# A change to a kernel

A Trainium2 kernel in Tile. Each change is traced through the code before it is run; then its result is given, and at the end why.

## The inputs

From the reference program:

~~~python
D_MODEL = 1024
BATCH = 1
SEQ = 1024
DEPTH = 1
HG_HEADS = 4
HG_HEAD_K = 128
HG_HEAD_V = 128
HG_KEY = HG_HEADS * HG_HEAD_K
HG_VAL = HG_HEADS * HG_HEAD_V
GLA_HEADS = 4
GLA_HEAD_K = 64
GLA_HEAD_V = 128
GLA_KEY = GLA_HEADS * GLA_HEAD_K
GLA_VAL = GLA_HEADS * GLA_HEAD_V
GLA_GATE_RANK = 16
GLA_GATE_NORMALIZER = 16.0
MIX_WIDTH = HG_VAL + GLA_VAL
IN_SPLITS = (HG_KEY, HG_KEY, HG_VAL, HG_VAL, GLA_KEY, GLA_KEY, GLA_VAL, GLA_GATE_RANK, GLA_VAL)
IN_WIDTH = sum(IN_SPLITS)
CHUNK = 64
PEER_HEADS = 8
PEER_N_KEYS = 128
PEER_N_EXPERTS = PEER_N_KEYS * PEER_N_KEYS
PEER_QUERY_DIM = 256
PEER_HALF = PEER_QUERY_DIM // 2
PEER_TOPK = 16
PEER_BLOCK = 128
EPS = 1e-6
kernel_name = "hymba_hgrn2_gla_peer_block"
_drawn_inputs = setup_inputs
def setup_inputs(seed: int = 0) -> dict:
    key = jax.random.key(seed)
    ks = jax.random.split(key, 16)
    nrm = jax.random.normal
    L = DEPTH
    return {
        "x": nrm(ks[0], (BATCH, SEQ, D_MODEL), jnp.float32),
        "norm1_g": 1.0 + 0.02 * nrm(ks[1], (L, D_MODEL), jnp.float32),
        "w_in": nrm(ks[2], (L, D_MODEL, IN_WIDTH), jnp.float32) * D_MODEL ** -0.5,
        "hg_lower_logits": 0.1 * nrm(ks[3], (L + 1, HG_KEY), jnp.float32),
        "hg_norm_g": 1.0 + 0.02 * nrm(ks[4], (L, HG_HEAD_V), jnp.float32),
        "gla_w_gate_up": nrm(ks[5], (L, GLA_GATE_RANK, GLA_KEY), jnp.float32) * GLA_GATE_RANK ** -0.5,
        "gla_b_gate": 0.1 * nrm(ks[6], (L, GLA_KEY), jnp.float32),
        "gla_norm_g": 1.0 + 0.02 * nrm(ks[7], (L, GLA_HEAD_V), jnp.float32),
        "w_out": nrm(ks[8], (L, MIX_WIDTH, D_MODEL), jnp.float32) * MIX_WIDTH ** -0.5,
        "norm2_g": 1.0 + 0.02 * nrm(ks[9], (L, D_MODEL), jnp.float32),
        "peer_w_q": nrm(ks[10], (L, D_MODEL, PEER_HEADS * PEER_QUERY_DIM), jnp.float32) * D_MODEL ** -0.5,
        "peer_sub_keys": nrm(ks[11], (L, PEER_HEADS, 2, PEER_N_KEYS, PEER_HALF), jnp.float32) * PEER_HALF ** -0.5,
        "peer_u": nrm(ks[12], (L, PEER_N_EXPERTS, D_MODEL), jnp.float32) * D_MODEL ** -0.5,
        "peer_v": nrm(ks[13], (L, PEER_N_EXPERTS, D_MODEL), jnp.float32) * 0.3,
        "norm_f_g": 1.0 + 0.02 * nrm(ks[14], (D_MODEL,), jnp.float32),
    }
def setup_inputs(seed=0):
    import zlib
    import numpy as np
    out = dict(_drawn_inputs(seed))
    spreads = {}
    factors = {'hg_lower_logits': 5.676,
     'hg_norm_g': 11.675,
     'gla_norm_g': 11.344,
     'norm2_g': 8.583,
     'norm_f_g': 8.249}
    for name, (base, spread) in spreads.items():
        noise = np.random.default_rng([zlib.crc32(name.encode()), seed]).standard_normal(out[name].shape)
        drawn = base * np.exp(spread * noise) if base else spread * noise
        out[name] = __import__('jax').numpy.asarray(drawn.astype(out[name].dtype))
    for name, factor in factors.items():
        out[name] = (out[name] * factor).astype(out[name].dtype)
    return out
~~~

## The kernel

This version passes the check below. Parts that the changes do not touch are left out, as marked.

~~~python
from contextlib import ExitStack
import numpy as np
import concourse.bass as bass
import concourse.tile as tile
from concourse import mybir
F32 = mybir.dt.float32
F32R = mybir.dt.float32r
I32 = mybir.dt.int32
U32 = mybir.dt.uint32
AF = mybir.ActivationFunctionType
OP = mybir.AluOpType
AX = mybir.AxisListType
PSUM = bass.MemoryType.PSUM
DRAM = bass.MemoryType.DRAM
P = 128
T = 1024
D = 1024
KD = D // P
HALF = 512
NL = 7
EPS = 1e-6
C_HQ, C_HF, C_HI, C_HG = 0, 512, 1024, 1536
C_GQ, C_GK, C_GV, C_GL, C_GG = 2048, 2304, 2560, 3072, 3088
# ... lines 24 to 40 left out
def nosync():
    return mybir.DependencyInfo(mybir.DependencyClass.NoSync, mybir.DependencyReason.DATA)
def rms_rstd(nc, pool, ss, n, name):
    ms = pool.tile(list(ss.shape), F32, name=name + "_ms")
    nc.vector.tensor_scalar(ms, ss, 1.0 / n, EPS, OP.mult, OP.add)
    mh = pool.tile(list(ss.shape), F32, name=name + "_mh")
    nc.gpsimd.memset(mh, -0.5)
    rs = pool.tile(list(ss.shape), F32, name=name + "_rs")
    nc.gpsimd.tensor_tensor(rs, ms, mh, OP.pow)
    return rs
def split(nc, hi, lo, src, hi_eng=None):
    if hi_eng is nc.vector:
        nc.vector.tensor_copy(hi, src)
    else:
        nc.scalar.activation(hi, src, AF.Copy)
    return nc.vector.tensor_sub(lo, src, hi.bitcast(F32))
def mm3(nc, out, l, r, start, stop):
    nc.tensor.matmul(out, l[0], r[0], start=start, stop=False)
    nc.tensor.matmul(out, l[0], r[1], start=False, stop=False)
    nc.tensor.matmul(out, l[1], r[0], start=False, stop=stop)
def attn_consts(nc, a, con, tmp):
    rraw = tmp.tile([P, 8 * P], F32, name="rraw")
    nc.sync.dma_start(rraw, a["c_r"])
    rr = con.tile([P, 8 * P], F32R, name="rr")
    nc.vector.tensor_copy(rr, rraw)
    uraw = tmp.tile([P, P], F32, name="uraw")
    nc.sync.dma_start(uraw, a["c_u"])
    ur = con.tile([P, P], F32R, name="ur")
    nc.vector.tensor_copy(ur, uraw)
    mask = con.tile([P, NL, P], I32, name="mask")
    nc.sync.dma_start(mask, a["c_mask"].rearrange("p (l c) -> p l c", l=NL))
    states = [con.tile([P, P], F32, name=f"st{i}") for i in range(6)]
# ... lines 73 to 75 left out
def mid_tiles(pool, i):
    return dict(q=pool.tile([P, 4, HALF], F32, name=f"qT{i}"), gq=pool.tile([P, 2, HALF], F32, name=f"gqT{i}"),
                fg=pool.tile([P, 4, 512], F32, name=f"fg{i}"), gk=pool.tile([P, 4, 256], F32, name=f"gk{i}"),
                gl=pool.tile([32, HALF], F32, name=f"glT{i}"))
def projections(tc, a, ident, mid, v_d, g_d):
    nc = tc.nc
    sigmoids = []
    with ExitStack() as c1:
        xt = c1.enter_context(tc.tile_pool(name="p1_xt", bufs=1, reuse_waits="tile"))
        ws = c1.enter_context(tc.tile_pool(name="p1_w", bufs=2, reuse_waits="tile"))
        cst = c1.enter_context(tc.tile_pool(name="p1_c", bufs=1, reuse_waits="tile"))
        ps = c1.enter_context(tc.tile_pool(name="p1_ps", bufs=4, reuse_waits="tile", space=PSUM))
        pst = c1.enter_context(tc.tile_pool(name="p1_pst", bufs=2, reuse_waits="tile", space=PSUM))
        xh = [xt.tile([P, KD, HALF], F32R, name=f"xh{i}") for i in range(2)]
        xl = [xt.tile([P, KD, HALF], F32R, name=f"xl{i}") for i in range(2)]
        n1 = cst.tile([P, D], F32, name="n1")
        nc.sync.dma_start(n1, a["norm1_g"].partition_broadcast(P).rearrange("p o d -> p (o d)"))
        prep = ExitStack()
        wk = prep.enter_context(tc.tile_pool(name="p1_x", bufs=2, reuse_waits="tile"))
        for ti in range(8):
            xs = wk.tile([P, D], F32, name="xs")
            nc.sync.dma_start(xs, a["x"][0, ti * P:(ti + 1) * P, :])
            xn = wk.tile([P, D], F32, name="xn")
            ss = wk.tile([P, 1], F32, name="ss")
# ... lines 100 to 103 left out
            for kg in range(2):
                tp = pst.tile([P, 4, P], F32, name="tp")
# ... lines 106 to 111 left out
        wk = c1.enter_context(tc.tile_pool(name="p1_wk", bufs=2, reuse_waits="tile"))
        lb0 = cst.tile([P, 2, 512], F32, name="lb0")
        nc.sync.dma_start(lb0, a["hg_lower_logits"].partition_broadcast(P))
        lbm = wk.tile([P, 512], F32, name="lbm")
# ... lines 116 to 121 left out
        lb = cst.tile([P, 512], F32, name="lb")
        nc.vector.tensor_mul(lb, lb0[:, 0], lbm)
        omlb = cst.tile([P, 512], F32, name="omlb")
        nc.vector.tensor_scalar(omlb, lb, -1.0, 1.0, OP.mult, OP.add)
        ng = [cst.tile([P, P], F32, name=f"ng{i}") for i in range(2)]
        nc.sync.dma_start(ng[0], a["hg_norm_g"].partition_broadcast(P).rearrange("p o d -> p (o d)"))
        nc.sync.dma_start(ng[1], a["gla_norm_g"].partition_broadcast(P).rearrange("p o d -> p (o d)"))
        def wload(col, n):
            raw = ws.tile([P, KD, 256], F32, name="w_raw", bufs=1)
            nc.sync.dma_start(raw[:, :, :n], a["w_in"][0, :, col:col + n].rearrange("(k p) n -> p k n", p=P))
            hi = ws.tile([P, KD, 256], F32R, name="w_hi")
            lo = ws.tile([P, KD, 256], F32R, name="w_lo")
            split(nc, hi[:, :, :n], lo[:, :, :n], raw[:, :, :n])
            return hi, lo
        def natural(col, evac):
            hi, lo = wload(col, 256)
            for pair in range(4):
                pt = ps.tile([P, 2, 256], F32, name="pp")
                for s in range(2):
                    hf, c = divmod(pair * 2 + s, 4)
                    cs = slice(c * P, (c + 1) * P)
                    for k in range(KD):
                        mm3(nc, pt[:, s], (xh[hf][:, k, cs], xl[hf][:, k, cs]), (hi[:, k], lo[:, k]),
                            k == 0, k == KD - 1)
                evac(pair // 2, pair % 2 * 2, pt)
        def transposed(col, n, evac):
            hi, lo = wload(col, n)
            for b in range(n // P):
                bs = slice(b * P, (b + 1) * P)
                for hf in range(2):
                    pt = ps.tile([P, HALF], F32, name="pp")
                    for k in range(KD):
                        mm3(nc, pt, (hi[:, k, bs], lo[:, k, bs]), (xh[hf][:, k], xl[hf][:, k]),
                            k == 0, k == KD - 1)
                    evac(b, hf, pt)
        def sigm(pt):
            sg = wk.tile([P, 512], F32, name="sg")
            sigmoids.append(nc.scalar.activation(sg, pt, AF.Sigmoid))
            return sg
        def flat(t):
            return t.rearrange("p a b -> p (a b)")
        for j in range(2):
            def ev(hf, c, pt, j=j):
                cols = slice(j * 256, j * 256 + 256)
                sg = sigm(flat(pt)).rearrange("p (a b) -> p a b", a=2)
                nc.gpsimd.tensor_mul(sg, sg, omlb[:, cols].unsqueeze(1).to_broadcast([P, 2, 256]))
                nc.vector.scalar_tensor_tensor(mid[hf]['fg'][:, c:c + 2, cols], sg, 1e-18,
                                               lb[:, cols].unsqueeze(1).to_broadcast([P, 2, 256]),
                                               OP.max, OP.add)
            natural(C_HF + j * 256, ev)
        for j in range(2):
            def ev(b, hf, pt, j=j):
                sg = sigm(pt)
                nc.vector.tensor_mul(mid[hf]['q'][:, j * 2 + b], sg, pt)
            transposed(C_HQ + j * 256, 256, ev)
        for m, base in enumerate((C_HG, C_GG)):
            for j in range(2):
                def ev(hf, c, pt, j=j, m=m):
                    sg = sigm(flat(pt))
                    gt = wk.tile([P, 2, 2, P], F32, name="gt")
                    nc.vector.tensor_mul(gt.rearrange("p a b c -> p (a b c)"), sg, flat(pt))
                    g2 = wk.tile([P, 4, P], F32, name="g2")
                    nc.gpsimd.tensor_mul(g2, gt.rearrange("p a b c -> p (a b) c"),
                                         ng[m].unsqueeze(1).to_broadcast([P, 4, P]))
                    nc.sync.dma_start(g_d[m][hf, :, c:c + 2, j * 256:j * 256 + 256],
                                      g2.rearrange("p (a b) c -> p a (b c)", a=2))
                natural(base + j * 256, ev)
        for m, base in enumerate((C_HI, C_GV)):
            for j in range(2):
                def ev(hf, c, pt, j=j, m=m):
                    vt = wk.tile([P, 2, 256], F32, name="vt")
                    nc.vector.tensor_copy(vt, pt)
                    nc.sync.dma_start(v_d[m][hf, :, c:c + 2, j * 256:j * 256 + 256], vt)
                natural(base + j * 256, ev)
        def ev(hf, c, pt):
            nc.vector.tensor_copy(mid[hf]['gk'][:, c:c + 2], pt)
        natural(C_GK, ev)
        def ev(b, hf, pt):
            nc.vector.tensor_scalar(mid[hf]['gq'][:, b], pt, 0.125, None, OP.mult)
        transposed(C_GQ, 256, ev)
        def ev(b, hf, pt):
            nc.gpsimd.memset(mid[hf]['gl'], 1.0)
            nc.vector.tensor_copy(mid[hf]['gl'][0:16], pt[0:16])
        transposed(C_GL, 128, ev)
    return sigmoids
def out_proj(tc, a, ident, half, mt_d, h_dram, hn_dram, hnT):
    nc = tc.nc
    with ExitStack() as c4:
        wo = c4.enter_context(tc.tile_pool(name="p4_wo", bufs=1, reuse_waits="tile"))
        wk = c4.enter_context(tc.tile_pool(name="p4_wk", bufs=2, reuse_waits="tile"))
        ps = c4.enter_context(tc.tile_pool(name="p4_ps", bufs=4, space=PSUM, reuse_waits="tile"))
        pst = c4.enter_context(tc.tile_pool(name="p4_pst", bufs=2, space=PSUM, reuse_waits="tile"))
        mh = wo.tile([P, KD, HALF], F32R, name="mh")
        ml = wo.tile([P, KD, HALF], F32R, name="ml")
        for k in range(KD):
            mt = wk.tile([P, HALF], F32, name="mt")
            nc.sync.dma_start(mt, mt_d[k])
            split(nc, mh[:, k], ml[:, k], mt)
        hs = [wo.tile([P, D], F32, name=f"h{c}") for c in range(4)]
# ... lines 221 to 223 left out
        n2 = wo.tile([P, D], F32, name="n2")
        nc.sync.dma_start(n2, a["norm2_g"].partition_broadcast(P).rearrange("p o d -> p (o d)"))
        def transposed(c, hn):
            for kg in range(2):
                tp = pst.tile([P, 4, P], F32, name="tp")
                for k in range(4):
                    kk = kg * 4 + k
                    nc.tensor.transpose(tp[:, k], hn[:, kk * P:(kk + 1) * P], ident)
                ks, cs = slice(kg * 4, kg * 4 + 4), slice(c * P, (c + 1) * P)
                split(nc, hnT[0][:, ks, cs], hnT[1][:, ks, cs], tp)
        late = None
        for j in range(2):
            js = slice(j * HALF, (j + 1) * HALF)
            wp = []
            for q in range(4):
                raw = wk.tile([P, 2, HALF], F32, name="wo_r")
                nc.sync.dma_start(raw, a["w_out"][0, q * 256:(q + 1) * 256, js].rearrange("(k p) n -> p k n", p=P))
                wh = wk.tile([P, 2, HALF], F32R, name="wo_h", bufs=5)
                wl = wk.tile([P, 2, HALF], F32R, name="wo_l", bufs=5)
                split(nc, wh, wl, raw)
                wp += [(wh[:, 0], wl[:, 0]), (wh[:, 1], wl[:, 1])]
            for c in range(4):
                cs = slice(c * P, (c + 1) * P)
                pt = ps.tile([P, HALF], F32, name="po")
# ... lines 248 to 253 left out
                if j:
                    t0 = half * HALF + c * P
                    nc.sync.dma_start(h_dram[t0:t0 + P, :], hs[c])
                    ss = wk.tile([P, 1], F32, name="ss")
                    hn = wk.tile([P, D], F32, name="hn")
# ... lines 259 to 264 left out
        yield Work(span=OPS)
        transposed(*late)
def attention(tc, ident, cs, half, m, wgu, v_d, g_d, mt_d, banks):
    nc = tc.nc
    with ExitStack() as c3:
        ep = c3.enter_context(tc.tile_pool(name="p2_e", bufs=2, reuse_waits="tile"))
        sp = c3.enter_context(tc.tile_pool(name="p2_s", bufs=2, reuse_waits="tile"))
        lp = c3.enter_context(tc.tile_pool(name="p2_l", bufs=1, reuse_waits="tile"))
        ps_m = c3.enter_context(tc.tile_pool(name="p2_psm", bufs=banks[0], space=PSUM, reuse_waits="tile"))
        ps_g = c3.enter_context(tc.tile_pool(name="p2_psg", bufs=banks[1], space=PSUM, reuse_waits="tile"))
        ps = c3.enter_context(tc.tile_pool(name="p2_ps", bufs=banks[2], space=PSUM, reuse_waits="tile"))
# ... lines 276 to 301 left out
class Recurrence:
    def __init__(self, k0, kind, hf, gate_src, qT, kn, wgu, v_d, g_d, states, mt_d):
        self.__dict__.update(k0)
        self.kind, self.hf, self.src, self.qT, self.kn, self.wgu = kind, hf, gate_src, qT, kn, wgu
        self.v_d, self.g_d, self.states, self.mt_d = v_d, g_d, states, mt_d
        self.W = 512 if kind == "h" else 256
        self.nblk = self.W // P
        self.esc = 1.0 if kind == "h" else 1.0 / 16.0
        self.heads = ((slice(0, P), 0),) if kind == "h" else ((slice(0, 64), 0), (slice(64, P), 1))
        self.nh = len(self.heads)
        self.lfh, self.lfl, self.kdec, self.ready = [None] * 4, [None] * 4, None, {}
    def gates(self, c):
        nc, W = self.nc, self.W
        if c == 0:
            self.kdec = self.lp.tile([P, 4, W], F32, name="kdec" + self.kind)
        lf = self.sp.tile([P, 512], F32, name="lf")[:, :W]
# ... lines 318 to 320 left out
        else:
            zp = self.ps.tile([P, 512], F32, name="pm")[:, :W]
            nc.tensor.matmul(zp, self.src[0:17, c * P:(c + 1) * P], self.wgu[0:17, :], start=True, stop=True)
            az = self.sp.tile([P, 256], F32, name="az")
# ... lines 325 to 328 left out
        lfh = self.lfh[c] = self.lp.tile([P, W], F32R, name=f"lfh{self.kind}{c}")
        lfl = self.lfl[c] = self.lp.tile([P, W], F32R, name=f"lfl{self.kind}{c}")
        split(nc, lfh, lfl, lf)
        kp = self.ps.tile([P, 512], F32, name="pm")[:, :W]
# ... lines 333 to 336 left out
    def decays(self, b):
# ... lines 338 to 340 left out
        def begin():
            d["vt"] = self.lp.tile([P, 4, 256], F32, name="vt", bufs=2)[:, :, :nh * P]
            nc.sync.dma_start(d["vt"], self.v_d[self.hf, :, :, b * nh * P:(b + 1) * nh * P])
            d["e"] = self.ep.tile([P, 4, 8, P], F32, name="e")
            kp = self.ps.tile([P, 4, P], F32, name="pm")
            for c in range(4):
                nc.tensor.transpose(kp[:, c], self.kn[:, c, bs], self.ident)
            d["kT"] = self.sp.tile([P, 4, P], F32, name="kT")
            nc.scalar.activation(d["kT"], kp, AF.Copy)
        def decay(q, c):
            mp = self.ps_m.tile([P, 4, P], F32, name="mp")
            rs = self.rr[:, q * 512:(q + 1) * 512]
            nc.tensor.matmul(mp.rearrange("p a b -> p (a b)"), self.lfh[c][:, bs], rs, start=True, stop=False)
            nc.tensor.matmul(mp.rearrange("p a b -> p (a b)"), self.lfl[c][:, bs], rs, start=False, stop=True)
            nc.scalar.activation(d["e"][:, c, q * 4:(q + 1) * 4], mp, AF.Exp, scale=self.esc)
        def level(l):
            m = 1 << l
            def half(t, s):
                return t.rearrange("p c (n s m) -> p c n s m", s=2, m=m)[:, :, :, s]
            for src, s in ((d["kT"], 0), (q4, 1)):
                ev, sv = half(d["e"][:, :, l], s), half(src, s)
                nc.vector.tensor_mul(ev, ev, sv)
        def states():
            dc = self.sp.tile([P, 4], F32, name="dc")
            nc.vector.tensor_copy(dc, d["e"][:, :, 7, 127])
            nc.vector.tensor_mul(d["e"][:, :, 7], d["e"][:, :, 7], q4)
            pu = [self.ps.tile([P, 4, P], F32, name="pm") for _ in heads]
# ... lines 368 to 371 left out
            sb = d["sb"] = self.sp.tile([P, 4, P], F32, name="sb")
# ... lines 373 to 381 left out
    def head(self, b, hx):
        nc, sp, ps, ps_g = self.nc, self.sp, self.ps, self.ps_g
        rows = self.heads[hx][0]
        d = self.ready[b]
        if hx == 0:
            d["gt"] = self.lp.tile([P, 4, 256], F32, name="gt")[:, :, :self.nh * P]
# ... lines 388 to 391 left out
        st = sp.tile([P, 4, P], F32, name="st")
        gp = ps_g.tile([P, 4, P], F32, name="gp")
# ... lines 394 to 396 left out
        for l in range(NL):
            m = 1 << l
            gp = ps_g.tile([P, 4, P], F32, name="gp")
# ... lines 400 to 403 left out
            def right(t):
                return t.rearrange("p c (n s m) -> p c n s m", s=2, m=m)[:, :, :, 1]
            nc.vector.copy_predicated(right(st), mk, right(gp))
            yield
        op = ps.tile([P, 4, P], F32, name="pm")
# ... lines 409 to 411 left out
        o = sp.tile([P, 4, P], F32, name="o")
        nc.scalar.activation(o, op, AF.Square)
        ss = sp.tile([P, 4], F32, name="oss")
        nc.vector.tensor_reduce(ss, o, AX.X, OP.add)
        rs = rms_rstd(nc, sp, ss, P, "o")
        nc.vector.tensor_mul(o, op, rs.unsqueeze(2).to_broadcast([P, 4, P]))
        nc.gpsimd.tensor_mul(o, o, gt[:, :, vs])
        def late():
            tp = ps.tile([P, 4, P], F32, name="pm")
            for c in range(4):
                nc.tensor.transpose(tp[:, c], o[:, c], self.ident)
            hv = b * self.nh + hx
            mo = sp.tile([P, 4, P], F32, name="mo")
            nc.scalar.activation(mo, tp, AF.Copy)
            dst = self.mt_d[hv if self.kind == "h" else 4 + hv]
            nc.scalar.dma_start(dst.rearrange("p (c t) -> p c t", c=4), mo)
        self.late = late
NH = 8
TOPK = 16
ROWS = (16, 8, 5, 4, 3)
NCAND = sum(ROWS) + 3 * 2 + 8
NEG = -3.3e38
def top16(nc, pool, jobs, n, name):
# ... lines 435 to 437 left out
    for vals, idxs, src in jobs:
        rep = pool.tile([P, n], F32, name=name, bufs=2 * len(jobs))
        nc.vector.match_replace(rep, vals[:, 0:8], src, NEG)
        reps.append(rep)
    for vals, idxs, src in jobs:
        nc.vector.max_index(idxs[:, 0:8], vals[:, 0:8], src)
# ... lines 444 to 447 left out
def scores(tc, a, hnT, sc_dram):
    nc = tc.nc
    with ExitStack() as c1:
        hp = c1.enter_context(tc.tile_pool(name="r_h", bufs=1, reuse_waits="tile"))
        wk = c1.enter_context(tc.tile_pool(name="r_wk", bufs=2, reuse_waits="tile"))
        ps = c1.enter_context(tc.tile_pool(name="r_ps", bufs=2, space=PSUM, reuse_waits="tile"))
        hh, hl = hnT
        sk = hp.tile([P, 16, P], F32, name="sk")
        nc.sync.dma_start(sk, a["c_sk"])
        for h in range(NH):
            raw = wk.tile([P, KD, 256], F32, name="wq_raw", bufs=1)
            nc.sync.dma_start(raw, a["peer_w_q"][0, :, h * 256:(h + 1) * 256].rearrange("(k p) n -> p k n", p=P))
            wh = wk.tile([P, KD, 256], F32R, name="wq_h")
            wl = wk.tile([P, KD, 256], F32R, name="wq_l")
            split(nc, wh, wl, raw)
            so = wk.tile([P, 4, 2, P], F32, name="so", bufs=1)
            for s in range(2):
                qp = ps.tile([P, HALF], F32, name="qp")
                ss = slice(s * P, (s + 1) * P)
                for k in range(KD):
                    mm3(nc, qp, (wh[:, k, ss], wl[:, k, ss]), (hh[:, k], hl[:, k]), k == 0, k == KD - 1)
                qs = wk.tile([P, HALF], F32, name="qs")
                nc.scalar.activation(qs, qp, AF.Copy)
                sp = ps.tile([P, 4, P], F32, name="sp")
                for c in range(4):
                    nc.tensor.matmul(sp[:, c], qs[:, c * P:(c + 1) * P], sk[:, 2 * h + s], start=True, stop=True)
                nc.scalar.activation(so[:, :, s], sp, AF.Copy)
                yield Work(pe=6.3, dve=1.4, span=6.5)
            nc.scalar.dma_start(sc_dram[h], so)
def select(tc, wk, iota, sc_dram, e_out, g_out):
    nc = tc.nc
    ef = wk.tile([P, 4, NH, TOPK], F32, name="ef", bufs=1)
    gn = g_out.rearrange("p c (h k) -> p c h k", h=NH)
    late = []
    iota_b = iota[:, :NCAND].unsqueeze(1).unsqueeze(1).to_broadcast([P, 2, TOPK, NCAND])
    for h in range(NH):
        sc = wk.tile([P, 4, 2, P], F32, name="sc", bufs=3)
        nc.sync.dma_start(sc, sc_dram[h])
        top = wk.tile([P, 4, 2, TOPK], F32, name="top")
        ix = wk.tile([P, 4, 2, TOPK], U32, name="ix")
        for s in range(2):
            top16(nc, wk, [(top[:, c, s], ix[:, c, s], sc[:, c, s]) for c in range(4)], P, "rep")
            if late:
                late.pop(0)()
            yield Work(dve=5, span=5 * SEL)
        ixf = wk.tile([P, 4, 2, TOPK], F32, name="ixf")
        nc.vector.tensor_copy(ixf, ix)
        nc.vector.tensor_scalar(ixf[:, :, 0], ixf[:, :, 0], 128.0, None, OP.mult)
        cand = wk.tile([P, 4, NCAND], F32, name="cand")
        ce = wk.tile([P, 4, NCAND], F32, name="ce")
        for eng, dst, src in ((nc.vector, cand, top), (nc.gpsimd, ce, ixf)):
            off = 0
            for i, n in enumerate(ROWS):
                eng.tensor_add(dst[:, :, off:off + n], src[:, :, 0, i:i + 1].to_broadcast([P, 4, n]),
                               src[:, :, 1, :n])
                off += n
            eng.tensor_add(dst[:, :, off:off + 6].rearrange("p c (a b) -> p c a b", b=2),
                           src[:, :, 0, 5:8].unsqueeze(3).to_broadcast([P, 4, 3, 2]),
                           src[:, :, 1, 0:2].unsqueeze(2).to_broadcast([P, 4, 3, 2]))
            eng.tensor_add(dst[:, :, off + 6:], src[:, :, 0, 8:16], src[:, :, 1, 0:1].to_broadcast([P, 4, 8]))
        best = wk.tile([P, 4, TOPK], F32, name="best")
        pos = wk.tile([P, 4, TOPK], U32, name="pos")
        top16(nc, wk, [(best[:, c], pos[:, c], cand[:, c]) for c in range(4)], NCAND, "rep2")
        yield Work(dve=5, pool=1, span=5 * SEL)
        pf = wk.tile([P, 4, TOPK], F32, name="pf")
        nc.vector.tensor_copy(pf, pos)
        eqs = []
        for c in range(0, 4, 2):
            eq = wk.tile([P, 2, TOPK, NCAND], F32, name="eq")
            nc.vector.tensor_tensor(eq, pf[:, c:c + 2].unsqueeze(3).to_broadcast([P, 2, TOPK, NCAND]), iota_b,
                                    OP.is_equal)
            nc.gpsimd.tensor_mul(eq, eq, ce[:, c:c + 2].unsqueeze(2).to_broadcast([P, 2, TOPK, NCAND]))
            eqs.append(eq)
        sh = wk.tile([P, 4, TOPK], F32, name="sh")
        nc.vector.tensor_sub(sh, best, best[:, :, 0:1].to_broadcast([P, 4, TOPK]))
        nc.scalar.activation(sh, sh, AF.Exp)
        def finish(h=h, eqs=eqs, sh=sh):
            for c, eq in zip((0, 2), eqs):
                nc.vector.tensor_reduce(ef[:, c:c + 2, h], eq, AX.X, OP.add)
            sm = wk.tile([P, 4], F32, name="sm")
            nc.vector.tensor_reduce(sm, sh, AX.X, OP.add)
            nc.vector.reciprocal(sm, sm)
            nc.vector.tensor_mul(gn[:, :, h], sh, sm.unsqueeze(2).to_broadcast([P, 4, TOPK]))
        late.append(finish)
        yield Work(dve=6, pool=7, span=6 * SEL)
    late.pop(0)()
    nc.vector.tensor_copy(e_out, ef.rearrange("p c h k -> p c (h k)"))
class Work:
    def __init__(self, pe=0.0, dve=0.0, pool=0.0, dma=0.0, span=0.0, row=0.0, last=None):
        self.last = last
        self.by = dict(pe=pe, dve=dve, pool=pool, dma=dma, span=span, row=row)
class Weave:
    SLACK = 12.0
    def __init__(self):
        self.t = dict.fromkeys(Work().by, 0.0)
        self.fillers = []
        self.last = None
        self.parts = 0
    def add(self, w):
        self.last = w.last or self.last
        for k, v in w.by.items():
            self.t[k] += v
    def fill(self):
        now = max(self.t.values())
        for k in self.t:
            self.t[k] = max(self.t[k], now - self.SLACK)
        progress = True
        while progress:
            progress = False
            for f in list(self.fillers):
                if f.done:
                    self.fillers.remove(f)
                    continue
                w = next((w for w in f.options if all(self.t[k] + v <= now for k, v in w.by.items() if v)), None)
                if w is not None:
                    f.emit(w)
                    self.add(w)
                    progress = True
    def run(self, stream):
        self.parts = 0
        for w in stream:
            self.parts += 1
            self.add(w)
            self.fill()
    def emit(self, filler):
        w = filler.options[0]
        filler.emit(w)
        self.add(w)
        self.fill()
    def finish(self, filler):
        while not filler.done:
            self.emit(filler)
class ActivationRows:
    def __init__(self, weave, tc, a, pool, hn_dram, e, act, tiles):
        self.weave, self.tc, self.ahead = weave, tc, []
        self.set_pace(PACE[0])
        self.todo = [(c, s) for c in tiles for s in range(P)]
        self.done = False
        self.args = (tc.nc, a, pool, hn_dram, e, act)
        self.total, self.first = len(self.todo), tiles[0]
    def set_pace(self, row):
        self.options = [Work(dve=1.2, pool=1.0, dma=1.6, row=row), Work(pool=2.8, dma=1.6, row=row)]
    def finished(self):
        return (self.total - len(self.todo) - len(self.ahead)) // P
    def emit(self, w):
        nc, a, pool, hn_dram, e, act = self.args
        c, s = self.todo.pop(0)
        if s == 0:
            self.flush(0)
            self.hb = pool.tile([P, D], F32, name="g_hn", bufs=1)
            nc.sync.dma_start(self.hb, hn_dram[c * P:(c + 1) * P, :])
        ut = pool.tile([P, D], F32, name="g_u", bufs=ROW_LAG + 1)
        load = nc.gpsimd.indirect_dma_start(out=ut, out_offset=None, in_=a["c_u_rows"],
                                            in_offset=bass.IndirectOffsetOnAxis(ap=e[:, c, s:s + 1], axis=0))
        if self.weave.last:
            self.tc.add_manual_dep(load.ins, self.weave.last.ins.name, nosync(), reason="pace")
        self.ahead.append((ut, self.hb, c, s, w.by["dve"]))
        self.done = not self.todo
        self.flush(0 if self.done else ROW_LAG)
    def flush(self, keep):
        while len(self.ahead) > keep:
            ut, hb, c, s, on_dve = self.ahead.pop(0)
            nc, dst = self.args[0], self.args[5][:, c - self.first, s:s + 1]
            if on_dve:
                nc.vector.scalar_tensor_tensor(ut, ut, 1.0, hb, OP.mult, OP.mult, accum_out=dst)
            else:
                nc.gpsimd.tensor_mul(ut, ut, hb)
                nc.scalar.activation(ut, ut, AF.Copy, accum_out=dst)
class DenseProducts:
    def __init__(self, tc, a, up, ps, hd):
        self.nc, self.a, self.up, self.ps, self.hd = tc.nc, a, up, ps, hd
        self.args = (tc.nc,)
        self.todo, self.done = [(j, []) for j in range(P)], False
        self.last = self.ahead = None
    def add(self, cols, *ops):
        part = (cols, ops)
        seen = [j for j in range(P) if all(j != t for t, _ in self.todo)]
        for _, parts in self.todo:
            parts.append(part)
        self.todo += [(j, [part]) for j in seen]
    @property
    def options(self):
        pe = sum(5.3 * ops[0].shape[2] / HALF * (3 if len(ops) > 1 else 4) / 3 for _, ops in self.todo[0][1])
        return [Work(pe=pe, dve=U_DVE, dma=1.6 + 0.75 * len(self.todo[0][1]), last=self.last)]
    def prepare(self):
        nc, up = self.nc, self.up
        j, parts = self.todo[0]
        ur = up.tile([P, KD, P], F32, name="ur")
        nc.sync.dma_start(ur, self.a["c_u_t"][j])
        uh = ul = None
        if any(len(ops) > 1 for _, ops in parts):
            uh = up.tile([P, KD, P], F32R, name="uh")
            ul = up.tile([P, KD, P], F32R, name="ul")
            self.last = split(nc, uh, ul, ur)
        return ur, uh, ul
    def emit(self, w):
        nc, up = self.nc, self.up
        ur, uh, ul = self.ahead or self.prepare()
        j, parts = self.todo.pop(0)
        self.ahead = self.prepare() if self.todo else None
        for cols, ops in parts:
            n = ops[0].shape[2]
            hps = self.ps.tile([P, HALF], F32, name="hps")[:, :n]
            for k in range(KD):
                if len(ops) > 1:
                    mm3(nc, hps, (uh[:, k], ul[:, k]), (ops[0][:, k], ops[1][:, k]), k == 0, k == KD - 1)
                else:
                    nc.tensor.matmul(hps, ur[:, k], ops[0][:, k], start=k == 0, stop=k == KD - 1)
            ht = up.tile([P, HALF], F32, name="ht")[:, :n]
            nc.scalar.activation(ht, hps, AF.Copy)
            nc.scalar.dma_start(self.hd[j, :, cols], ht)
        self.done = not self.todo
class Steps:
    def __init__(self, gen, work, ready=lambda n: True):
        self.gen, self.work, self.ready, self.n, self.done = gen, work, ready, 0, False
    @property
    def options(self):
        return [self.work] if self.ready(self.n) else []
    def emit(self, w):
        self.done = next(self.gen, None) is None
        self.n += 1
def scatter_dense(tc, con, wk, ps, e, weights, tiles, gd, nob, lag, act=None):
    nc = tc.nc
    iota = con["iota"].unsqueeze(1).to_broadcast([P, 4, P])
    def cols(t, t0):
        return t[:, t0:t0 + 4].unsqueeze(2).to_broadcast([P, 4, P])
    def place(c, tb, t4, ot, oi, oj):
        pt = ps.tile([P, 4, P], F32, name="tp")
        for q in range(4):
            nc.tensor.matmul(pt[:, q], oi[:, q], oj[:, q], start=True, stop=True)
        nc.scalar.activation(ot[:, :, t4 * 4:t4 * 4 + 4].rearrange("p j t -> p t j"), pt, AF.Copy)
        if t4 == 7:
            nc.scalar.dma_start(gd[:, c * 4 + tb], ot)
    ahead = []
    for c in tiles:
        if act is not None:
            nc.scalar.activation(act[:, c - tiles[0]], act[:, c - tiles[0]], AF.Gelu)
            nc.vector.tensor_mul(weights[:, c], weights[:, c], act[:, c - tiles[0]])
        ints = wk.tile([P, 2, P], I32, name="ints", bufs=1)
        nc.vector.tensor_scalar(ints[:, 0], e[:, c], 7, None, OP.arith_shift_right)
        nc.vector.tensor_scalar(ints[:, 1], e[:, c], 127, None, OP.bitwise_and)
        fl = wk.tile([P, 2, P], F32, name="fl", bufs=1)
        nc.vector.tensor_copy(fl, ints)
        if act is not None:
            yield Work(dve=0.5)
        tp = ps.tile([P, 4, P], F32, name="tp")
        for q, src in enumerate((fl[:, 0], fl[:, 1], weights[:, c])):
            nc.tensor.transpose(tp[:, q], src, con["ident"])
        sm = wk.tile([P, 3, P], F32, name="sm", bufs=1)
        nc.scalar.activation(sm, tp[:, 0:3], AF.Copy)
        if act is not None:
            yield Work(dve=0.5)
        for tb in range(4):
            ot = wk.tile([P, P, 32], F32, name="ot", bufs=nob)
            for t4 in range(8):
                t0 = tb * 32 + t4 * 4
                oi = wk.tile([P, 4, P], F32, name="oi", bufs=lag + 1)
                nc.vector.tensor_tensor(oi, iota, cols(sm[:, 0], t0), OP.is_equal)
                oj = wk.tile([P, 4, P], F32, name="oj", bufs=lag + 1)
                nc.vector.tensor_tensor(oj, iota, cols(sm[:, 1], t0), OP.is_equal)
                nc.gpsimd.tensor_mul(oj, oj, cols(sm[:, 2], t0))
                ahead.append((c, tb, t4, ot, oi, oj))
                if len(ahead) == lag:
                    place(*ahead.pop(0))
                if c == tiles[-1] and tb == 3 and t4 == 7:
                    for late in ahead:
                        place(*late)
                yield Work(pe=0.9, dve=1.2, pool=1, dma=0.7, span=SCD)
def experts(tc, a, acc, gd, hd, tiles_b, tiles_a, groups):
    nc = tc.nc
    tiles = list(tiles_a) + list(tiles_b)
    NT, na = len(tiles), len(tiles_a)
    deep = NT <= 4
    with ExitStack() as c2:
        gp = c2.enter_context(tc.tile_pool(name="d_g", bufs=2, reuse_waits="tile"))
        raw = c2.enter_context(tc.tile_pool(name="d_raw", bufs=4 if deep else 2, reuse_waits="tile"))
        vp = c2.enter_context(tc.tile_pool(name="d_v", bufs=2 * JG if deep else JG + 1, reuse_waits="tile"))
        ps_o = c2.enter_context(tc.tile_pool(name="d_pso", bufs=6, space=PSUM, reuse_waits="tile"))
        v_rows = a["peer_v"][0].rearrange("(i j) d -> j i d", j=P)
        def blocks(t):
            return t.rearrange("p (b t) -> p b t", t=32)
        for jg in groups:
            js = slice(jg * JG, (jg + 1) * JG)
            gt = gp.tile([P, 4 * NT, JG, 32], F32, name="gt")
            for ts, o in ((tiles_a, 0), (tiles_b, na)):
                if ts:
                    nc.sync.dma_start(gt[:, 4 * o:4 * (o + len(ts))], gd[:, 4 * ts[0]:4 * (ts[-1] + 1), js, :])
            ws, vs = [], []
            for jj in range(JG):
                vr = raw.tile([P, D], F32, name="vr")
                nc.sync.dma_start(vr, v_rows[jg * JG + jj])
                if na:
                    ge = gp.tile([P, na * P], F32, name="ge")
                    nc.sync.dma_start(ge, hd[jg * JG + jj])
                    nc.scalar.activation(ge, ge, AF.Gelu)
                    nc.gpsimd.tensor_mul(gt[:, :4 * na, jj], blocks(ge), gt[:, :4 * na, jj])
                vh = vp.tile([P, D], F32R, name="vh")
                vl = vp.tile([P, D], F32R, name="vl")
                split(nc, vh, vl, vr)
                wh = vp.tile([P, NT * P], F32R, name="wh")
                wl = vp.tile([P, NT * P], F32R, name="wl")
                last = split(nc, blocks(wh), blocks(wl), gt[:, :, jj])
                ws.append((wh, wl))
                vs.append((vh, vl))
                yield Work(pe=1.3 * NT, dve=2.0 + 0.5 * NT, pool=1.0, dma=3.0, span=1.3 * NT + 0.2, last=last)
            for c, t in enumerate(tiles):
                cs = slice(c * P, (c + 1) * P)
                for dh in range(2):
                    ds = slice(dh * HALF, (dh + 1) * HALF)
                    op = ps_o.tile([P, HALF], F32, name="op")
                    for jj in range(JG):
                        mm3(nc, op, (ws[jj][0][:, cs], ws[jj][1][:, cs]), (vs[jj][0][:, ds], vs[jj][1][:, ds]),
                            jj == 0, jj == JG - 1)
                    nc.vector.tensor_add(acc[t][:, ds], op, acc[t][:, ds])
def acc_tiles(tc, pool, h_dram, tiles, acc):
    for t in tiles:
        acc[t] = pool.tile([P, D], F32, name=f"acc{t}")
        tc.nc.sync.dma_start(acc[t], h_dram[t * P:(t + 1) * P, :])
def final_norm(tc, a, wk, acc, tiles, out):
    nc = tc.nc
    nf = wk.tile([P, D], F32, name="nf", bufs=1)
    nc.sync.dma_start(nf, a["norm_f_g"].partition_broadcast(P))
    for t in tiles:
        o = wk.tile([P, D], F32, name="o")
        ss = wk.tile([P, 1], F32, name="ss")
        nc.scalar.activation(o, acc[t], AF.Square, accum_out=ss)
        rs = rms_rstd(nc, wk, ss, D, "f")
        nc.vector.scalar_tensor_tensor(o, acc[t], rs, nf, OP.mult, OP.mult)
        nc.sync.dma_start(out[0, t * P:(t + 1) * P, :], o)
    yield Work()
NA = 6
PACE = (8.0, 4.5)
U_DVE = 1.2
SEL = 1.3
SCD = 1.5
LAG = 5
OPS = 4.0
S0 = 1.2
ATT = 2.3
ROW_LAG = 2
X = 18
JG = 4
def block_kernel(tc, a, out):
    nc = tc.nc
    with ExitStack() as ctx:
        dram = ctx.enter_context(tc.tile_pool(name="top_dram", bufs=1, space=DRAM))
        h_dram = dram.tile([T, D], F32, name="h_dram")
        hn_dram = dram.tile([T, D], F32, name="hn_dram")
        v_d = [dram.tile([2, P, 4, 512], F32, name=f"v_d{i}") for i in range(2)]
        g_d = [dram.tile([2, P, 4, 512], F32, name=f"g_d{i}") for i in range(2)]
        mt_d = [dram.tile([KD, P, HALF], F32, name=f"mt_d{i}") for i in range(2)]
        sc_d = [dram.tile([NH, P, 4, 2, P], F32, name=f"sc_d{i}") for i in range(2)]
        gd = dram.tile([P, T // 32, P, 32], F32, name="gd")
        hd = dram.tile([P, P, NA * P], F32, name="hd")
        def left(stack, name, bufs=1, **kw):
            return stack.enter_context(tc.tile_pool(name=name, bufs=bufs, reuse_waits="tile", **kw))
        def right(stack, name, bufs=1):
            return left(stack, name, bufs, side="right")
        def hnT_tiles(p, n):
            return [p.tile([P, KD, n * P], F32R, name=f"hnT_{x}") for x in ("h", "l")]
        cp = left(ctx, "con")
        con = dict(ident=cp.tile([P, P], F32, name="ident"), iota=cp.tile([P, P], F32, name="iota"))
        nc.sync.dma_start(con["ident"], a["c_id"])
        nc.sync.dma_start(con["iota"], a["c_iota"])
        mx = ExitStack()
        mc = left(mx, "mx_con")
        with tc.tile_pool(name="mx_tmp", bufs=1, reuse_waits="tile") as tmp:
            cs = attn_consts(nc, a, mc, tmp)
        wgu = mc.tile([32, 256], F32, name="wgu")
        nc.gpsimd.memset(wgu, 0.0)
        nc.sync.dma_start(wgu[0:16, :], a["gla_w_gate_up"][0])
        nc.sync.dma_start(wgu[16:17, :], a["gla_b_gate"])
        mids, mid = [None, None], [None, None]
        for i in (1, 0):
            mids[i] = mx.enter_context(ExitStack())
            mid[i] = mid_tiles(left(mids[i], f"mid{i}"), i)
        sigmoids = projections(tc, a, con["ident"], mid, v_d, g_d)
        pre = nc.scalar.preload_act_table_set("natural_log_exp_and_others")
        for s in sigmoids:
            tc.add_manual_dep(pre.ins, s.ins.name, nosync(), reason="table order")
        weave = Weave()
        with tc.issue_after(pre.ins):
            weave.run(attention(tc, con["ident"], cs, 0, mid[0], wgu, v_d, g_d, mt_d[0], (3, 2, 3)))
        mids[0].close()
        us = ExitStack()
        hnT = hnT_tiles(right(us, "hnT0"), 4)
        weave.run(out_proj(tc, a, con["ident"], 0, mt_d[0], h_dram, hn_dram, hnT))
        weave.run(scores(tc, a, hnT, sc_d[0]))
        ps_h = left(us, "ps_h", 2, space=PSUM)
        dense = DenseProducts(tc, a, right(us, "u", 2), ps_h, hd)
        dense.add(slice(0, HALF), *hnT)
        weave.fillers.append(dense)
        attn = attention(tc, con["ident"], cs, 1, mid[1], wgu, v_d, g_d, mt_d[1], (2, 2, 2))
        with tc.issue_after(pre.ins):
            weave.run(attn)
        mx.close()
        hnT1 = hnT_tiles(right(us, "hnT1"), 4)
        weave.run(out_proj(tc, a, con["ident"], 1, mt_d[1], h_dram, hn_dram, hnT1))
        rp = left(ctx, "routed")
        e = rp.tile([P, 8, P], I32, name="e")
        g = rp.tile([P, 8, P], F32, name="g")
        act = rp.tile([P, 8 - NA, P], F32, name="act")
        gathered = range(NA, 8)
        us4 = right(us, "hn4")
        with ExitStack() as c1:
            sel = Steps(select(tc, left(c1, "sel0", 2), con["iota"], sc_d[0], e[:, 0:4], g[:, 0:4]),
                        Work(dve=5 * S0, pool=2))
            weave.fillers.append(sel)
            weave.run(scores(tc, a, hnT1, sc_d[1]))
            late = [t[:, :, :(NA - 4) * P] for t in hnT1]
            if NA == 5:
                hn4 = us4.tile([P, KD, P], F32, name="hn4")
                nc.vector.tensor_add(hn4, late[0].bitcast(F32), late[1].bitcast(F32))
                late = [hn4]
            dense.add(slice(HALF, NA * P), *late)
            sel.work = Work(dve=5, pool=2, span=5 * SEL)
            weave.finish(sel)
        gat = ExitStack()
        gpool = left(gat, "gat")
        with ExitStack() as c1:
            weave.run(select(tc, left(c1, "sel1", 2), con["iota"], sc_d[1], e[:, 4:], g[:, 4:]))
        rows = ActivationRows(weave, tc, a, gpool, hn_dram, e, act, gathered)
        weave.fillers.append(rows)
        with ExitStack() as c1:
            weave.run(scatter_dense(tc, con, left(c1, "sa_wk", 2), left(c1, "sa_ps", 4, space=PSUM),
                                    e, g, range(NA), gd, 2, LAG))
        if gathered:
            rows.set_pace(PACE[1])
        weave.finish(dense)
        us.close()
        acc = {}
        acc_tiles(tc, right(ctx, "acc_a"), h_dram, range(NA), acc)
        if gathered:
            with ExitStack() as c1:
                steps = Steps(scatter_dense(tc, con, right(c1, "sb_wk", 2), left(c1, "sb_ps", 2, space=PSUM),
                                            e, g, gathered, gd, 2, 2, act),
                              Work(dve=1.2, pool=1, dma=0.7), lambda n: weave.parts > 2 * JG and (rows.done or rows.finished() > n // 34))
                weave.fillers.insert(0, steps)
                weave.run(experts(tc, a, acc, gd, hd, [], range(NA), range(X)))
                weave.finish(rows)
                weave.finish(steps)
            gat.close()
            acc_tiles(tc, right(ctx, "acc_b"), h_dram, gathered, acc)
        weave.run(experts(tc, a, acc, gd, hd, gathered, range(NA), range(X, P // JG)))
        wk = left(ctx, "d_f", 2)
        weave.run(final_norm(tc, a, wk, acc, range(NA), out))
        if gathered:
            weave.run(experts(tc, a, acc, gd, hd, gathered, [], range(X)))
            weave.run(final_norm(tc, a, wk, acc, gathered, out))
def prepare(inputs):
    a = {n: np.ascontiguousarray(v) for n, v in inputs.items()}
    a.update(shape_constants())
    a["c_iota"] = np.ascontiguousarray(np.broadcast_to(np.arange(P, dtype=np.float32), (P, P)))
    a["c_sk"] = np.ascontiguousarray(a.pop("peer_sub_keys")[0].reshape(16, P, P).transpose(2, 0, 1))
    u = a.pop("peer_u")[0]
    a["c_u_rows"] = np.ascontiguousarray(u)
    a["c_u_t"] = np.ascontiguousarray(u.reshape(P, P, KD, P).transpose(1, 3, 2, 0))
    return a
def kernel(**inputs):
    import concourse.bacc as bacc
# ... lines 908 to 911 left out
    for name, v in host.items():
        arrays["in_" + name] = v
        aps[name] = nc.dram_tensor("in_" + name, v.shape, mybir.dt.from_np(v.dtype), kind="ExternalInput").ap()
    out = nc.dram_tensor("out_0_dram", (1, T, D), F32, kind="ExternalOutput").ap()
    with tile.TileContext(nc) as tc:
        block_kernel(tc, aps, out)
    r = run_bass_kernel_spmd(nc, [arrays], core_ids=[0])
    return r.results[0]["out_0_dram"]
~~~

## The check

Each version is built for the chip and then run in the instruction-level simulator with its race detector on. The run must end, and the outputs must be finite and agree with the reference within bounds. A version can fail by a data race, a semaphore race, a deadlock, NaN or inf, wrong values, a read of memory that it has not written, or a refusal by the build. The simulator fills memory that was never written with NaN and refuses most reads of bytes that still belong to an earlier tile. Tile gives a tile its slot at its first write; tiles of one tag take their slots in the order in which the code first writes them, while other ready work may be reordered; a deadlock over slots is found when the kernel is built.

## Change 1, to the kernel above

~~~diff
--- before.py
+++ after.py
@@ -666,17 +666,18 @@
     def emit(self, w):
         self.done = next(self.gen, None) is None
         self.n += 1
-def scatter_dense(tc, con, wk, ps, e, weights, tiles, gd, nob, lag, act=None):
+def scatter_dense(tc, con, wk, ps, e, weights, tiles, gd, n, lag, act=None):
     nc = tc.nc
-    iota = con["iota"].unsqueeze(1).to_broadcast([P, 4, P])
-    def cols(t, t0):
-        return t[:, t0:t0 + 4].unsqueeze(2).to_broadcast([P, 4, P])
-    def place(c, tb, t4, ot, oi, oj):
-        pt = ps.tile([P, 4, P], F32, name="tp")
-        for q in range(4):
-            nc.tensor.matmul(pt[:, q], oi[:, q], oj[:, q], start=True, stop=True)
-        nc.scalar.activation(ot[:, :, t4 * 4:t4 * 4 + 4].rearrange("p j t -> p t j"), pt, AF.Copy)
-        if t4 == 7:
+    iota = con["iota"].unsqueeze(1).to_broadcast([P, n, P])
+    steps = 32 // n
+    work = Work(pe=0.11 * n, dve=0.3 + 0.39 * n, pool=0.2 + 0.4 * n, dma=0.17 * n, span=SCD * n / 4)
+    def place(c, tb, st, ot, oi, ow):
+        pt = ps.tile([P, n, 2, P], F32, name="pt")
+        for q in range(n):
+            nc.tensor.matmul(pt[:, q].rearrange("p a j -> p (a j)"), oi[:, q], ow[:, q].rearrange("p a j -> p (a j)"),
+                             start=True, stop=True)
+        nc.vector.tensor_add(ot[:, :, st * n:(st + 1) * n].rearrange("p j t -> p t j"), pt[:, :, 0], pt[:, :, 1])
+        if st == steps - 1:
             nc.scalar.dma_start(gd[:, c * 4 + tb], ot)
     ahead = []
     for c in tiles:
@@ -690,29 +691,36 @@
         nc.vector.tensor_copy(fl, ints)
         if act is not None:
             yield Work(dve=0.5)
-        tp = ps.tile([P, 4, P], F32, name="tp")
+        tp = ps.tile([P, n, 2, P], F32, name="pt").rearrange("p a b j -> p (a b) j")
         for q, src in enumerate((fl[:, 0], fl[:, 1], weights[:, c])):
             nc.tensor.transpose(tp[:, q], src, con["ident"])
-        sm = wk.tile([P, 3, P], F32, name="sm", bufs=1)
-        nc.scalar.activation(sm, tp[:, 0:3], AF.Copy)
+        sm = wk.tile([P, 2, P], F32, name="sm", bufs=1)
+        nc.scalar.activation(sm, tp[:, 0:2], AF.Copy)
+        sw = wk.tile([P, 2, P], F32R, name="sw", bufs=1)
+        split(nc, sw[:, 0], sw[:, 1], tp[:, 2])
         if act is not None:
             yield Work(dve=0.5)
         for tb in range(4):
-            ot = wk.tile([P, P, 32], F32, name="ot", bufs=nob)
-            for t4 in range(8):
-                t0 = tb * 32 + t4 * 4
-                oi = wk.tile([P, 4, P], F32, name="oi", bufs=lag + 1)
-                nc.vector.tensor_tensor(oi, iota, cols(sm[:, 0], t0), OP.is_equal)
-                oj = wk.tile([P, 4, P], F32, name="oj", bufs=lag + 1)
-                nc.vector.tensor_tensor(oj, iota, cols(sm[:, 1], t0), OP.is_equal)
-                nc.gpsimd.tensor_mul(oj, oj, cols(sm[:, 2], t0))
-                ahead.append((c, tb, t4, ot, oi, oj))
+            ot = wk.tile([P, P, 32], F32, name="ot")
+            for st in range(steps):
+                ts = slice(tb * 32 + st * n, tb * 32 + (st + 1) * n)
+                def cols(t):
+                    return t[:, ts].unsqueeze(2).to_broadcast([P, n, P])
+                oi = wk.tile([P, n, P], F32R, name="oi", bufs=lag + 1)
+                nc.vector.tensor_tensor(oi, iota, cols(sm[:, 0]), OP.is_equal)
+                oj = wk.tile([P, n, P], F32, name="oj")
+                nc.vector.tensor_tensor(oj, iota, cols(sm[:, 1]), OP.is_equal)
+                ow = wk.tile([P, n, 2, P], F32R, name="ow", bufs=lag + 1)
+                nc.gpsimd.tensor_mul(ow, oj.unsqueeze(2).to_broadcast([P, n, 2, P]),
+                                     sw.bitcast(F32)[:, :, ts].rearrange("p a t -> p t a").unsqueeze(3)
+                                     .to_broadcast([P, n, 2, P]))
+                ahead.append((c, tb, st, ot, oi, ow))
                 if len(ahead) == lag:
                     place(*ahead.pop(0))
-                if c == tiles[-1] and tb == 3 and t4 == 7:
+                if c == tiles[-1] and tb == 3 and st == steps - 1:
                     for late in ahead:
                         place(*late)
-                yield Work(pe=0.9, dve=1.2, pool=1, dma=0.7, span=SCD)
+                yield work
 def experts(tc, a, acc, gd, hd, tiles_b, tiles_a, groups):
     nc = tc.nc
     tiles = list(tiles_a) + list(tiles_b)
@@ -779,7 +787,7 @@
 PACE = (8.0, 4.5)
 U_DVE = 1.2
 SEL = 1.3
-SCD = 1.5
+SCD = 2.1
 LAG = 5
 OPS = 4.0
 S0 = 1.2
@@ -869,8 +877,8 @@
         rows = ActivationRows(weave, tc, a, gpool, hn_dram, e, act, gathered)
         weave.fillers.append(rows)
         with ExitStack() as c1:
-            weave.run(scatter_dense(tc, con, left(c1, "sa_wk", 2), left(c1, "sa_ps", 4, space=PSUM),
-                                    e, g, range(NA), gd, 2, LAG))
+            weave.run(scatter_dense(tc, con, left(c1, "sa_wk", 2), left(c1, "sa_ps", 2, space=PSUM),
+                                    e, g, range(NA), gd, 4, LAG))
         if gathered:
             rows.set_pace(PACE[1])
         weave.finish(dense)
@@ -881,7 +889,7 @@
             with ExitStack() as c1:
                 steps = Steps(scatter_dense(tc, con, right(c1, "sb_wk", 2), left(c1, "sb_ps", 2, space=PSUM),
                                             e, g, gathered, gd, 2, 2, act),
-                              Work(dve=1.2, pool=1, dma=0.7), lambda n: weave.parts > 2 * JG and (rows.done or rows.finished() > n // 34))
+                              Work(dve=1.1, pool=1, dma=0.35), lambda n: weave.parts > 2 * JG and (rows.done or rows.finished() > n // 66))
                 weave.fillers.insert(0, steps)
                 weave.run(experts(tc, a, acc, gd, hd, [], range(NA), range(X)))
                 weave.finish(rows)
~~~

### Trace

1. The hunks, in order.
 - Signature: `nob` becomes `n` (tokens per step); `iota` is broadcast to `[P, n, P]`; `steps = 32 // n`; `work` is computed.
 - `place`: the PSUM tile becomes `[P, n, 2, P]` under tag "pt", each matmul has 256 columns, and a Vector `tensor_add` replaces the ScalarE copy into `ot`.
 - Per-tile setup: `tp` shares tag "pt", `sm` shrinks to two planes, and a new F32R tile `sw` is filled by `split`.
 - Inner loop: `oi` is F32R, `oj` takes the pool's default bufs, `ow` `[P, n, 2, P]` is new, and `yield work` replaces the constant.
 - `SCD` goes from 1.5 to 2.1.
 - First call: `sa_ps` bufs go from 4 to 2, with `n=4, lag=5`.
 - Second call: same numbers (`n=2, lag=2`), with the Work and the `n // 66` divisor changed.

2. PSUM space. With n=4 a "pt" tile is 4·2·128·4 = 4096 bytes, two banks. Two slots make four banks, and `ps_h` adds two for "hps", so six of eight. With n=2 a tile is 2048 bytes, one bank; two slots plus the six of `ps_o` make eight, after `us.close()` has released `ps_h`. A matmul into `pt[:, q]` covers 1024 bytes: q=0,1 fall in the first bank and q=2,3 in the second. None crosses a bank. Each has `start=True, stop=True` and nothing accumulates, so a clearing of written-bits by a neighbour in the bank costs nothing.

3. SBUF for the first call, in KiB per partition. `con` 1, `routed` 4+4+1 = 9, hnT0 32, `u` (4+4+4+2)·2 = 28, hnT1 32, `gat` 4+12 = 16: 118. `sa_wk`: ints 1, fl 1, sm 1, sw 1, ot 2·16 = 32, oi 6·2 = 12, oj 2·2 = 4, ow 6·4 = 24: 76. The sum is 194, under about 208 by 14. For the second call `sb_wk` is 1+1+1+1+32+3+2+6 = 47, against 47.5 before. Space closes.

4. Setup reads. For n=2 the view `"p a b j -> p (a b) j"` has four planes and for n=4 eight; transposes write planes 0, 1, 2. The reads are `tp[:, 0:2]` and `tp[:, 2]`, all written. `split(nc, sw[:, 0], sw[:, 1], tp[:, 2])` has ScalarE round the weight into plane 0, then Vector writes `src - hi` into plane 1. That subtraction takes one PSUM input (`tp`) and one SBUF input (`sw[:, 0]`). Both planes are written before `ow` reads them through `sw.bitcast(F32)`.

5. Is the GpSimd product legal? `nc.gpsimd.tensor_mul(ow, oj..., sw...)` has output free dims (n, 2, 128), first input steps (128, 0, 1), second input steps (1, 128, 0). That is three free dims. The passing `ce[:, c:c + 2].unsqueeze(2)` product on GpSimd already needs three that do not merge. All operands are in SBUF, so the ban on PSUM for that engine is respected. Values: `oj` is 0 or 1, so `ow` holds exactly hi or lo, already rounded for F32R.

6. Slots and the pipeline. For n=4: steps = 8. At trips 0 to 3 `ahead` grows to 4. At trip 4 it reaches 5 and trip 0 is placed. From then on four entries stay open, with six slots each of `oi` and `ow`. At the last trip (`tb == 3 and st == 7`) one is popped and the other four are placed by the `late` loop. `oj` is consumed by the GpSimd product in its own trip, so two slots suffice. For n=2: steps = 16, last `st` 15; lag 2 leaves one open with three slots.
 Can `tp` of the next tile block on "pt" slots? Pending `place` calls allocate their "pt" later in code order, and earlier "pt" tiles are released by their `tensor_add`, which depends on no later `tp`. No cycle appears.

7. Indices. `ts` runs from `tb*32 + st*n`; for n=4, tb=3, st=7 it is 124 to 128. `ot[:, :, st*n:(st+1)*n]` at st=7 is 28 to 32. All 32 columns are covered before the DMA on the last step. `cols` reads `ts` at once, so late binding does no harm. The divisor 66 matches two setup yields plus 64 steps; tile 6 starts its first step at count 0 and needs `rows.finished() > 0`, tile 7 starts at count 66 and needs `> 1` or `rows.done`.

8. The evacuation: `nc.vector.tensor_add(ot[...], pt[:, :, 0], pt[:, :, 1])`. Where are its two tensor inputs? `pt` comes from `ps`, which is `sa_ps` or `sb_ps`, both `space=PSUM`. Both inputs are therefore PSUM tensor operands of a single Vector instruction. The Trainium skill's PSUM page allows at most one tensor input from PSUM for a VectorE instruction; given two, the second reads as zeros and the chip raises no error. Its exemptions are pointer scalars and the match-value-load pairs; this is neither. `pt[:, :, 1]` is a full `[P, n, P]` tensor.

9. Does any other printed line do this and stand? The printed Vector two-input instructions on PSUM, such as `tensor_mul(sg, sg, pt)`, `tensor_add(acc[t][:, ds], op, acc[t][:, ds])`, `tensor_mul(o, op, rs...)` and the subtraction in `split`, each take one PSUM tensor and one SBUF tensor. So the new line has no counterpart among the printed lines.

10. How would it show? A builder that enforces the operand rule refuses the kernel at the first `place`, before anything runs. If the rule is modelled only at run time, `pt[:, :, 1]` reads as zeros, so `ot` gets the hi part alone: the gate weights lose their F32R residue, a small relative error that may or may not stay within bounds. If neither enforces it, the sum is right. No NaN or race arises, since Tile orders the add after the matmuls on those banks.

11. Weighing. Spaces, slots, indices, dtypes and the new `sw` reads close. The one fault is certain on every schedule: the two-PSUM-input `tensor_add`. It breaks an operand rule fixed when the instruction is created, so the first meeting point is the build. The forecast is a refusal by the build, with slightly wrong gates as the next possibility.

Verdict before the run: the build refuses it (chance of passing: 20 in 100).

### Result

The version was refused by the build.

~~~text
AssertionError: tensor_tensor: in0 and in1 cannot both be in PSUM; an instruction reads at most one non-scalar input from PSUM (copy one to SBUF first)
  line 880, in block_kernel: weave.run(scatter_dense(tc, con, left(c1, "sa_wk", 2), left(c1, "sa_ps", 2, space=PSUM),
  line 568, in run: for w in stream:
  line 719, in scatter_dense: place(*ahead.pop(0))
  line 679, in place: nc.vector.tensor_add(ot[:, :, st * n:(st + 1) * n].rearrange("p j t -> p t j"), pt[:, :, 0], pt[:, :, 1])
~~~

## Trying a fix

Step 8 found this fault: the message's in0 and in1 are `pt[:, :, 0]` and `pt[:, :, 1]` at line 679, reached from the `sa_ps` call. `sb_ps` shares that line. ScalarE must move one half to `ot` first, keeping the 256-column matmuls.

~~~diff
--- before.py
+++ after.py
@@ -677,5 +677,7 @@
             nc.tensor.matmul(pt[:, q].rearrange("p a j -> p (a j)"), oi[:, q], ow[:, q].rearrange("p a j -> p (a j)"),
                              start=True, stop=True)
-        nc.vector.tensor_add(ot[:, :, st * n:(st + 1) * n].rearrange("p j t -> p t j"), pt[:, :, 0], pt[:, :, 1])
+        dst = ot[:, :, st * n:(st + 1) * n].rearrange("p j t -> p t j")
+        nc.scalar.activation(dst, pt[:, :, 0], AF.Copy)
+        nc.vector.tensor_add(dst, pt[:, :, 1], dst)
         if st == steps - 1:
             nc.scalar.dma_start(gd[:, c * 4 + tb], ot)
~~~

The add now reads one PSUM tensor and one SBUF tensor, and its in-place output has the same view as its second input. Tile orders it after the ScalarE copy and before the DMA of `ot`. No tile or byte is added, so the space totals stand. The remaining risk is a fault hidden behind the refusal, such as the GpSimd write of the F32R tile `ow`, which has no printed counterpart. Chance of passing: 86 in 100.

The patched version passed the check.

The run confirms that the build accepts the patched add and that both calls of `scatter_dense` pass with `n=4` and `n=2`; the patched version was not run on a chip. The patch cures the fault for the check and keeps the 256-column F32R matmuls. It gives up the evacuation by Vector alone: ScalarE again copies at each step, and the add waits for that copy. The "must" before the patch is too strong: a Vector copy of one half to `ot` would meet the operand rule as well.

## Why change 1 failed

The rule that decides the case is the operand limit of a Vector instruction: at most one tensor input from PSUM. It stands on the Trainium skill's PSUM page, and the builder enforces it. Before the change, `place` evacuated its PSUM tile with one `nc.scalar.activation(..., pt, AF.Copy)`, whose single tensor input could not break the limit.

On a chip. The build refuses this version, so no program exists and nothing reaches a chip.

The trace in hindsight. The forecast was right, and for the real cause. Step 8 decided it by tracing both inputs to one PSUM pool. Step 10's "at the first `place`" agrees with the traceback, which goes through `place(*ahead.pop(0))` under the first call.

One quotation in step 9 is false: "`tensor_mul(sg, sg, pt)`". The printed line is `nc.vector.tensor_mul(mid[hf]['q'][:, j * 2 + b], sg, pt)`; its inputs are still one SBUF tile and one PSUM tile. Step 5's "`ow` holds exactly hi or lo" is loose: where `oj` is 0, `ow` holds 0, which changes nothing in the verdict.

The recounts hold: 118 + 76 = 194 KiB, six and eight PSUM banks, six slots of `oi` and `ow`.

The result settles step 10's open question of whether the builder enforces the rule. Its other branches were not run. The patched version leaves the spaces, slots and indices of steps 2 to 7 unchanged, and it passed.

To carry over. When a change replaces a one-input evacuation of PSUM by a two-input Vector instruction, trace each tensor input to its pool: at most one may lie in PSUM, and two planes of the same PSUM tile count as two inputs. Pointer scalars do not count, nor do the inputs of the match pairs that step 8 names.
